# A change to a kernel

A Trainium2 kernel in Tile. Each change is traced through the code before it is run; then its result is given, and at the end why.

## The inputs

From the reference program:

~~~python
D_MODEL = 1024
BATCH = 1
SEQ = 256
DEPTH = 1
N_MEM = 256
CONV_CH = D_MODEL
CONV_WIDTH = 31
N_HEADS = 8
HEAD_DIM = D_MODEL // N_HEADS
ATTN_W = N_HEADS * HEAD_DIM
IDX_HEADS = 8
IDX_DIM = 64
TOPK_MAX = 256
Q_BLOCK = 128
X_HEADS = 4
X_HEAD_DIM = 128
X_W = X_HEADS * X_HEAD_DIM
D_FF = 4 * D_MODEL
EPS = 1e-6
IN_SIZES = (CONV_CH, CONV_CH, ATTN_W, ATTN_W, ATTN_W, IDX_HEADS * IDX_DIM, IDX_DIM, IDX_HEADS, D_MODEL, D_MODEL)
IN_WIDTH = sum(IN_SIZES)
kernel_name = "hybrid_conformer_dsa_gated_block"
_drawn_inputs = setup_inputs
def setup_inputs(seed: int = 0) -> dict:
    key = jax.random.key(seed)
    ks = jax.random.split(key, 24)
    f32 = jnp.float32
    def w(k, shape, fan_in):
        return jax.random.normal(k, shape, f32) * (fan_in ** -0.5)
    def gain(k, shape):
        return 1.0 + 0.02 * jax.random.normal(k, shape, f32)
    def bias(k, shape):
        return 0.02 * jax.random.normal(k, shape, f32)
    return {
        "x": jax.random.normal(ks[0], (BATCH, SEQ, D_MODEL), f32),
        "mem": jax.random.normal(ks[1], (BATCH, N_MEM, D_MODEL), f32),
        "norm_mix_g": gain(ks[2], (DEPTH, D_MODEL)),
        "w_in": w(ks[3], (DEPTH, D_MODEL, IN_WIDTH), D_MODEL),
        "b_gate": bias(ks[4], (DEPTH, 2 * D_MODEL)),
        "conv_w": w(ks[5], (DEPTH, CONV_WIDTH, CONV_CH), CONV_WIDTH),
        "conv_b": bias(ks[6], (DEPTH, CONV_CH)),
        "conv_ln_g": gain(ks[7], (DEPTH, CONV_CH)),
        "conv_ln_b": bias(ks[8], (DEPTH, CONV_CH)),
        "w_conv_out": w(ks[9], (DEPTH, CONV_CH, D_MODEL), CONV_CH),
        "w_attn_out": w(ks[10], (DEPTH, ATTN_W, D_MODEL), ATTN_W),
        "w_mix_out": w(ks[11], (DEPTH, D_MODEL, D_MODEL), D_MODEL),
        "norm_x_g": gain(ks[12], (DEPTH, D_MODEL)),
        "norm_mem_g": gain(ks[13], (DEPTH, D_MODEL)),
        "wx_q": w(ks[14], (DEPTH, D_MODEL, X_W), D_MODEL),
        "wx_kv": w(ks[15], (DEPTH, D_MODEL, 2 * X_W), D_MODEL),
        "wx_o": w(ks[16], (DEPTH, X_W, D_MODEL), X_W),
        "norm_ffn_g": gain(ks[17], (DEPTH, D_MODEL)),
        "w_ff1": w(ks[18], (DEPTH, D_MODEL, D_FF), D_MODEL),
        "w_ff2": w(ks[19], (DEPTH, D_FF, D_MODEL), D_FF),
        "norm_final_g": gain(ks[20], (D_MODEL,)),
    }
def setup_inputs(seed=0):
    import zlib
    import numpy as np
    out = dict(_drawn_inputs(seed))
    spreads = {}
    factors = {'norm_mix_g': 3.263,
     'b_gate': 8.0,
     'conv_b': 3.866,
     'conv_ln_g': 7.228,
     'conv_ln_b': 8.0,
     'norm_x_g': 8.0,
     'norm_mem_g': 8.0,
     'norm_ffn_g': 9.772,
     'norm_final_g': 8.86}
    for name, (base, spread) in spreads.items():
        noise = np.random.default_rng([zlib.crc32(name.encode()), seed]).standard_normal(out[name].shape)
        drawn = base * np.exp(spread * noise) if base else spread * noise
        out[name] = __import__('jax').numpy.asarray(drawn.astype(out[name].dtype))
    for name, factor in factors.items():
        out[name] = (out[name] * factor).astype(out[name].dtype)
    return out
~~~

## The kernel

This version passes the check below.

~~~python
from contextlib import ExitStack
import concourse.bass as bass
import concourse.tile as tile
from concourse import mybir
from concourse.masks import make_identity
from concourse._compat import with_exitstack
F32 = mybir.dt.float32
F32R = mybir.dt.float32r
BF16 = mybir.dt.bfloat16
AF = mybir.ActivationFunctionType
ALU = mybir.AluOpType
AX = mybir.AxisListType
PSUM = bass.MemoryType.PSUM
P = 128
D = 1024
S = 256
KT = D // P
EPS = 1e-6
TAPS = 31
NH = 8
HD = 128
XH = 4
K_TOP = 64
IDX_SCALE = float((8 ** -0.5) * (64 ** -0.5))
ATT_SCALE = float(HD ** -0.5)
NEG_FILL = -1.0e38
NEG_TAKEN = -3.4e38
NEG_BIAS = -1.0e30
STREAM = (
    [("conv", i) for i in range(4)]
    + [("qi", i) for i in range(2)]
    + [("ki", 0)]
    + [("conv", i) for i in range(4, 8)]
    + [("gc", i) for i in range(4)]
    + [("ga", i) for i in range(4)]
    + [("v", i) for i in range(4)]
    + [(n, i) for i in range(4) for n in ("q", "k")]
    + [("xk", i) for i in range(2)]
    + [("ao", i) for i in range(4)]
    + [("xv", i) for i in range(2)]
    + [("co", i) for i in range(4)]
    + [("mix", i) for i in range(4)]
    + [("xq", i) for i in range(2)]
    + [("xo", i) for i in range(2)]
    + [("f1", 0), ("f1", 1)]
    + [(n, i) for i in range(14) for n, i in (("f1", i + 2), ("f2", i))]
    + [("f2", 14), ("f2", 15)]
)
INDEX = {c: n for n, c in enumerate(c for c in STREAM if c[0] != "ki")}
NK = 72
N_CHUNK = KT * S
HALVES = 6
EARLY = (3,)
WHOLE = (("conv", 0), )
class Counted:
    def __init__(self, engine, price):
        self.engine, self.price, self.total = engine, price, 0.0
    def __getattr__(self, name):
        fn = getattr(self.engine, name)
        def call(*args, **kwargs):
            out = kwargs["out"] if "out" in kwargs else args[0]
            n = 1
            for d in out.shape[1:]:
                n *= d
            self.total += self.price(n, args, kwargs)
            return fn(*args, **kwargs)
        return call
def pe_price(n, args, kwargs):
    return n / 2.4 * (1 if args[1].dtype == F32R else 4) + 3
def dve_price(n, args, kwargs):
    pointer = any(isinstance(a, bass.AP) and a.shape[-1] == 1 for a in list(args[2:]) + list(kwargs.values()))
    return n / 0.96 + (125 if pointer else 70)
@with_exitstack
def block_kernel(ctx, tc, x, xt, mem, memt, wst, wki, vecs, convw, out):
    nc = tc.nc
    ctx.enter_context(tc.manual_schedule())
    pe = Counted(nc.tensor, pe_price)
    dve = Counted(nc.vector, dve_price)
    act = nc.scalar.activation
    cst = ctx.enter_context(tc.tile_pool(name="cst", bufs=1))
    big = ctx.enter_context(tc.tile_pool(name="big", bufs=1))
    raws = ctx.enter_context(tc.tile_pool(name="raws", bufs=3))
    highs = ctx.enter_context(tc.tile_pool(name="highs", bufs=HALVES))
    lows = ctx.enter_context(tc.tile_pool(name="lows", bufs=HALVES))
    work = ctx.enter_context(tc.tile_pool(name="work", bufs=2))
    small = ctx.enter_context(tc.tile_pool(name="small", bufs=4))
    psum = ctx.enter_context(tc.tile_pool(name="psum", bufs=2, space=PSUM))
    def t8(name, dt=F32, shape=(P, KT, S)):
        return big.tile(list(shape), dt, tag="t8", bufs=12, name=name)
    def w2(name, dt=F32, shape=(P, 512)):
        return work.tile(list(shape), dt, tag="w2", bufs=8, name=name)
    def bank(tag, bufs, name):
        return psum.tile([P, 512], F32, tag=tag, bufs=bufs, name=name)
    def ps_mm(name):
        return bank("mm", 2, name)
    def ps_acc(name):
        return bank("acc", 4, name)
    def ps_aux(name):
        return bank("aux", 2, name)
    prepared, whole = {}, {}
    nload = [0]
    high_jobs, low_jobs = [], []
    def load(parts=1):
        if nload[0] >= len(STREAM):
            return
        c = nload[0]
        nload[0] += 1
        key = STREAM[c]
        raw = t8(f"raw{c}", F32, (P, N_CHUNK)) if c in EARLY else raws.tile([P, N_CHUNK], F32, tag="raw", name=f"raw{c}")
        n = KT * NK if key[0] == "ki" else N_CHUNK
        src = wki if key[0] == "ki" else wst[INDEX[key]]
        for q in range(parts):
            ns = slice(q * n // parts, (q + 1) * n // parts)
            nc.sync.dma_start(raw[:, ns], src[:, ns])
        if key in WHOLE:
            whole[key] = raw.rearrange("p (k n) -> p k n", k=2 * KT)
            return
        parts = 1 if key[0] == "ki" else 2
        for q in range(parts):
            ns = slice(q * n // parts, (q + 1) * n // parts)
            high_jobs.append(lambda ns=ns, q=q, last=q == parts - 1: high(key, c, raw, ns, q, last))
    def high(key, c, raw, ns, q, last):
        n = ns.stop - ns.start
        hi = highs.tile([P, N_CHUNK // 2], F32R, tag="hi", name=f"hi{c}_{q}")[:, :n]
        lo = lows.tile([P, N_CHUNK // 2], F32R, tag="lo", name=f"lo{c}_{q}")[:, :n]
        act(hi, raw[:, ns], AF.Copy)
        def low():
            dve.tensor_tensor(out=lo, in0=raw[:, ns], in1=hi.bitcast(F32), op=ALU.subtract)
            prepared[(*key, q)] = (hi, lo)
            if last and c not in EARLY:
                load()
        low_jobs.append(low)
    def split_high():
        if high_jobs and nsplit[0] - nused[0] < HALVES - 1:
            nsplit[0] += 1
            high_jobs.pop(0)()
    def split_low():
        if low_jobs:
            low_jobs.pop(0)()
    nsplit, nused = [0], [0]
    def weights(kind, i, half, kt):
        key = (kind, i, half)
        while key not in prepared:
            split_high()
            split_low()
        nused[0] += 1
        return [w.rearrange("p (k n) -> p k n", k=kt) for w in prepared.pop(key)]
    chains, fill, turn, done = [], [], [0], []
    def split_ahead():
        split_low()
        split_high()
    def tick():
        for c in list(chains):
            if next(c, "end") == "end":
                chains.remove(c)
        while (len(fill) > 1 or (fill and (len(done) > 5 or nused[0] < 5))) and dve.total < pe.total:
            fill_one()
        dve.total = max(dve.total, pe.total - 2000)
    def fill_one():
        q = fill[turn[0] % min(2, len(fill))]
        turn[0] += 1
        q.pop(0)()
        if not q:
            fill.remove(q)
    def finish(chain):
        while chain in chains:
            tick()
    def start(gen):
        chains.append(gen)
        return gen
    def split(hi, lo, src):
        act(hi, src, AF.Copy)
        dve.tensor_tensor(out=lo, in0=src, in1=hi.bitcast(F32), op=ALU.subtract)
    def mm3(ps, ah, al, bh, bl, start, stop):
        pe.matmul(ps, ah, bh, start=start, stop=False)
        pe.matmul(ps, ah, bl, start=False, stop=False)
        pe.matmul(ps, al, bh, start=False, stop=stop)
    def tile_b(ps, w, x2, kts=range(KT)):
        ps = ps[: w[0].shape[2]]
        for kt in kts:
            mm3(ps[:, :S], w[0][:, kt, :], w[1][:, kt, :], x2[0][:, kt, :], x2[1][:, kt, :], kt == 0, kt == KT - 1)
    def form_b(kind, i, x2, after):
        for ct in range(2):
            w = weights(kind, i, ct, KT)
            split_ahead()
            ps = ps_mm(f"ps_{kind}{i}{ct}")
            tile_b(ps, w, x2)
            after(2 * i + ct, ps[:, :S])
            tick()
    def form_b_late(kind, i, x2, after, late=1):
        ws, banks = [], []
        for ct in range(2):
            ws.append(weights(kind, i, ct, KT))
            split_ahead()
            banks.append(ps_mm(f"ps_{kind}{i}{ct}")[:, :S])
            tile_b(banks[ct], ws[ct], x2, range(KT - late))
        for ct in range(2):
            tile_b(banks[ct], ws[ct], x2, range(KT - late, KT))
            after(2 * i + ct, banks[ct])
            tick()
    def copy_to(dst):
        return lambda ct, ps: act(dst[:, ct, :], ps, AF.Copy)
    x_rm = t8("x_rm", F32, (P, 2, D))
    for rb in range(2):
        nc.sync.dma_start(x_rm[:, rb, :], x[rb * P : (rb + 1) * P, :])
    vec = cst.tile([P, 80], F32, name="vec")
    nc.gpsimd.dma_start(vec, vecs)
    bgc, bga, cvb, lng, lnb, g_mix, g_mem, g_x, g_ffn, g_out = (vec[:, 8 * j : 8 * j + 8] for j in range(10))
    cw = cst.tile([P, KT, TAPS], F32, name="cw")
    for parts in (2, 2, 1):
        load(parts)
    nc.sync.dma_start(cw, convw.rearrange("p (k t) -> p k t", k=KT))
    for c in EARLY:
        load()
    zero = w2("zero")
    nc.vector.memset(zero, 0.0)
    zero_r = cst.tile([P, 512], F32R, name="zero_r")
    nc.vector.tensor_copy(zero_r, zero)
    ident = cst.tile([P, P], F32, name="ident")
    make_identity(nc, ident)
    half = cst.tile([P, 2], F32, name="half")
    nc.gpsimd.memset(half, -0.5)
    onesd = cst.tile([P, P], F32, name="onesd")
    nc.gpsimd.memset(onesd, 1.0 / D)
    kiz = cst.tile([P, 2, S], F32, name="kiz")
    nc.gpsimd.memset(kiz, 0.0)
    nc.scalar.activation(half, half, AF.Sigmoid, bias=0.0, scale=0.0)
    nc.gpsimd.memset(half, -0.5)
    ps = ps_aux("ps_warm")
    for j in range(10):
        nc.tensor.matmul(ps, zero_r[:, :P], zero_r, start=True, stop=True)
    def power(ms, name):
        rs = small.tile([P, 2], F32, tag="rs", name=f"rs_{name}")
        nc.gpsimd.tensor_tensor(out=rs, in0=ms, in1=half, op=ALU.pow)
        return rs
    def row_square(src, rb, ss):
        junk = w2(f"junk_{src.name if hasattr(src, 'name') else ''}{rb}", BF16, (P, D))
        act(junk, src[:, rb, :], AF.Square, accum_out=ss[:, rb : rb + 1])
    def rsqrt(sums, name):
        ps = ps_aux(f"ps_{name}")
        for rb in range(2):
            pe.matmul(ps[:, 2 * rb : 2 * rb + 2], sums[:, rb * P : rb * P + P], onesd[:, :2], start=True, stop=True)
        ms = small.tile([P, 2], F32, tag="ms", name=f"ms_{name}")
        dve.tensor_scalar(ms, ps[:, :4].rearrange("p (r t) -> p r t", r=2)[:, :, 0], EPS, None, ALU.add)
        return power(ms, name)
    def spread(cols, name):
        ps = ps_aux(f"ps_{name}")
        for rb in range(2):
            pe.transpose(ps[:, rb * P : rb * P + P], cols[:, rb : rb + 1].to_broadcast([P, P]), ident)
        return ps[:, :S]
    def scaled_parts(hi, lo, src, gain):
        act(hi, src, AF.Copy, scale=gain)
        dve.scalar_tensor_tensor(out=lo, in0=src, scalar=gain, in1=hi.bitcast(F32), op0=ALU.mult, op1=ALU.subtract)
    n2 = t8("n_h", F32R), t8("n_l", F32R)
    n_f = t8("n_f")
    ss = small.tile([P, 2], F32, tag="ss", name="ss_n")
    ptn = [ps_acc(f"pt_n{c}") for c in range(4)]
    for rb in range(2):
        row_square(x_rm, rb, ss)
    for rb in range(2):
        ms = small.tile([P, 1], F32, tag="ms1", name=f"ms_n{rb}")
        dve.tensor_scalar(ms, ss[:, rb : rb + 1], 1.0 / D, EPS, ALU.mult, ALU.add)
        rs = small.tile([P, 1], F32, tag="rs1", name=f"rs_n{rb}")
        nc.gpsimd.tensor_tensor(out=rs, in0=ms, in1=half[:, 0:1], op=ALU.pow)
        dve.tensor_scalar(x_rm[:, rb, :], x_rm[:, rb, :], rs[:, 0:1], None, ALU.mult)
        for kt in range(KT):
            pe.transpose(ptn[kt // 2][:, (kt % 2) * S + rb * P : (kt % 2) * S + rb * P + P],
                         x_rm[:, rb, kt * P : kt * P + P], ident)
    for kt in range(KT):
        act(n_f[:, kt, :], ptn[kt // 2][:, (kt % 2) * S : (kt % 2) * S + S], AF.Copy, scale=g_mix[:, kt : kt + 1])
    for c in range(4):
        cs = slice(2 * c, 2 * c + 2)
        split(n2[0][:, cs, :], n2[1][:, cs, :], n_f[:, cs, :])
    split_high()
    split_low()
    split_high()
    pe.total = dve.total = 0.0
    mem2 = t8("mem_h", F32R), t8("mem_l", F32R)
    rs_m = cst.tile([P, 2], F32, name="rs_m")
    mrb = cst.tile([P, S], F32, name="mrb")
    def memory():
        mem_rm = t8("mem_rm", F32, (P, 2, D))
        mem_t = t8("mem_t")
        nc.sync.dma_start(mem_rm, mem.rearrange("(r p) d -> p r d", p=P))
        nc.sync.dma_start(mem_t, memt)
        yield
        yield
        yield
        ss = small.tile([P, 2], F32, tag="ss", name="ss_m")
        for rb in range(2):
            row_square(mem_rm, rb, ss)
            yield
        dve.tensor_scalar(ss, ss, 1.0 / D, EPS, ALU.mult, ALU.add)
        nc.gpsimd.tensor_tensor(out=rs_m, in0=ss, in1=half, op=ALU.pow)
        yield
        act(mrb, spread(rs_m, "mrb"), AF.Copy)
        for kt in range(KT):
            scaled_parts(mem2[0][:, kt, :], mem2[1][:, kt, :], mem_t[:, kt, :], g_mem[:, kt : kt + 1])
            yield
    u = t8("u")
    acc = t8("acc")
    usum = cst.tile([P, S], F32, tag="sums", bufs=2, name="usum")
    def tap(t, s):
        def go():
            j = TAPS - 1 - s
            if s == 0:
                act(acc[:, t, :], u[:, t, :], AF.Identity, scale=cw[:, t, j : j + 1], bias=cvb[:, t : t + 1])
            else:
                dve.scalar_tensor_tensor(out=acc[:, t, s:], in0=u[:, t, : S - s], scalar=cw[:, t, j : j + 1],
                                         in1=acc[:, t, s:], op0=ALU.mult, op1=ALU.add)
            if s == TAPS - 1:
                done.append(t)
                if len(done) == KT:
                    start(layer_norm())
                if len(done) > 1:
                    nc.gpsimd.tensor_tensor(out=usum, in0=usum if len(done) > 2 else acc[:, done[0], :],
                                            in1=acc[:, t, :], op=ALU.add)
        return go
    def conv_tile(i, half):
        key = ("conv", i)
        w = weights("conv", i, half, KT) if key not in WHOLE else None
        split_ahead()
        ps = ps_mm(f"ps_conv{i}{half}")
        if w:
            tile_b(ps, w, n2)
        else:
            for kt in range(KT):
                pe.matmul(ps[:, :S], whole[key][:, half * KT + kt, :], n_f[:, kt, :], start=kt == 0, stop=kt == KT - 1)
        return ps
    def conv_in(i):
        psg = conv_tile(i, 0)
        sg = w2(f"sg{i}", F32, (P, S))
        act(sg, psg[:, :S], AF.Sigmoid)
        tick()
        psa = conv_tile(i, 1)
        dve.tensor_tensor(out=u[:, i, :], in0=psa[:, :S], in1=sg, op=ALU.mult)
        tick()
        tap(i, 0)()
        fill.append([tap(i, s) for s in range(1, TAPS)])
        if ("conv", i) in WHOLE:
            load()
    for i in range(4):
        conv_in(i)
        if i == 1:
            start(memory())
    qi_t = t8("qi_t", F32, (P, 4, S))
    for i in range(2):
        form_b("qi", i, n2, copy_to(qi_t))
    wk = weights("ki", 0, 0, KT)
    split_ahead()
    ps = ps_mm("ps_ki")
    tile_b(ps, wk, n2)
    for j in range(2):
        act(kiz[j * 64 : j * 64 + 64, j, :], ps[:64, :S], AF.Copy)
    wi_t = w2("wi_t", F32, (P, S))
    act(wi_t[64:NK, :], ps[64:NK, :S], AF.Copy, scale=IDX_SCALE)
    tick()
    wi = cst.tile([P, 2, 8], F32, name="wi")
    bias = [cst.tile([P, P * (qb + 1)], F32, name=f"bias{qb}") for qb in range(2)]
    def causal(t, qb, value):
        tail = t[:, qb * P :]
        nc.gpsimd.affine_select(out=tail, in_=tail, pattern=[[-1, P]], compare_op=ALU.is_ge, fill=value,
                                base=0, channel_multiplier=1)
    def choose(qb, score):
        def turn(r):
            def go():
                m8 = small.tile([P, 8], F32, tag="m8", name=f"m8_{qb}_{r}")
                dve.max(out=m8, in_=score)
                dve.match_replace(out=score, in_to_replace=m8, in_values=score, imm_value=NEG_TAKEN)
            return go
        def mask():
            dve.tensor_scalar(bias[qb], score, -3.3e38, NEG_BIAS, ALU.is_gt, ALU.mult)
            causal(bias[qb], qb, NEG_BIAS)
        return [turn(r) for r in range(K_TOP // 8)] + [mask]
    def index_scores():
        ps = ps_aux("ps_wi")
        for rb in range(2):
            pe.transpose(ps[:, rb * 8 : rb * 8 + 8], wi_t[64:NK, rb * P : rb * P + P], ident[64:NK, 64:NK])
        dve.tensor_copy(wi, ps[:, :16].rearrange("p (r h) -> p r h", r=2))
        for qb in range(2):
            nk = P * (qb + 1)
            score = cst.tile([P, nk], F32, name=f"score{qb}")
            for hp in range(4):
                ps = ps_acc(f"ps_idx{qb}{hp}").rearrange("p (j n) -> p j n", j=2)
                pe.matmul(ps[:, :, :nk], qi_t[:, hp, qb * P : qb * P + P], kiz[:, :, :nk], start=True, stop=True)
                rl = w2(f"rl{qb}{hp}", F32, (P, 2, S))
                act(rl[:, :, :nk], ps[:, :, :nk], AF.Relu)
                yield
                for j in range(2):
                    h = 2 * hp + j
                    if h == 0:
                        dve.tensor_scalar(score, rl[:, j, :nk], wi[:, qb, 0:1], None, ALU.mult)
                    else:
                        dve.scalar_tensor_tensor(out=score, in0=rl[:, j, :nk], scalar=wi[:, qb, h : h + 1], in1=score,
                                                 op0=ALU.mult, op1=ALU.add)
            causal(score, qb, NEG_FILL)
            yield
            fill.insert(0, choose(qb, score))
    start(index_scores())
    for i in range(4, 8):
        conv_in(i)
    gc_t, ga_t = t8("gc_t"), t8("ga_t")
    for kind, dst, b in (("gc", gc_t, bgc), ("ga", ga_t, bga)):
        for i in range(4):
            form_b(kind, i, n2,
                   lambda ct, ps: act(dst[:, ct, :], ps, AF.Sigmoid, bias=b[:, ct : ct + 1]))
    def form_a(kind, hf, x2, dst, scale):
        accs = [ps_acc(f"ps_{kind}{hf}{rb}") for rb in range(2)]
        for q in range(4):
            wh, wl = weights(kind, 2 * hf + q // 2, q % 2, 2)
            split_ahead()
            for rb in range(2):
                rows = slice(rb * P, rb * P + P)
                for k in range(2):
                    kt = 2 * q + k
                    mm3(accs[rb], x2[0][:, kt, rows], x2[1][:, kt, rows], wh[:, k, :], wl[:, k, :],
                        kt == 0, kt == KT - 1)
                if q == 3:
                    act(dst[:, rb, hf * 512 : hf * 512 + 512], accs[rb], AF.Copy, scale=scale[rb])
            tick()
    v_rm = t8("v_rm", F32, (P, 2, D))
    for hf in range(2):
        form_a("v", hf, n2, v_rm, (1.0, 1.0))
    u2 = []
    table = small.tile([P, 1], F32, tag="table", name="table")
    nc.gpsimd.memset(table, 0.0)
    def layer_norm():
        u2.extend((t8("u_h", F32R), t8("u_l", F32R)))
        yield
        yield
        mub = ps_acc("ps_mub")[:, :S]
        pe.matmul(mub, onesd, usum, start=True, stop=True)
        mub_s = w2("mub_s", F32, (P, S))
        act(mub_s, mub, AF.Copy)
        yield
        mub = mub_s.unsqueeze(1).to_broadcast([P, 2, S])
        vs = w2("vs", F32, (P, 2, S))
        pairs = [slice(2 * c, 2 * c + 2) for c in range(4)]
        for c, cs in enumerate(pairs):
            dve.tensor_tensor(out=acc[:, cs, :], in0=acc[:, cs, :], in1=mub, op=ALU.subtract)
            sq = vs if c == 0 else w2(f"sq_vr{c}", F32, (P, 2, S))
            act(sq, acc[:, cs, :], AF.Square)
            if c > 1:
                dve.tensor_tensor(out=vs, in0=vs, in1=before, op=ALU.add)
            before = sq
            if c % 2:
                yield
        dve.tensor_tensor(out=vs, in0=vs, in1=before, op=ALU.add)
        dve.tensor_tensor(out=vs[:, 0, :], in0=vs[:, 0, :], in1=vs[:, 1, :], op=ALU.add)
        yield
        yield
        rs = rsqrt(vs[:, 0, :], "vr")
        yield
        while len(headed) < NH:
            yield
        act(table, table, AF.Silu)
        rsb = w2("rsb", F32, (P, S))
        act(rsb, spread(rs, "rsb"), AF.Copy)
        yield
        rsb = rsb.unsqueeze(1).to_broadcast([P, 2, S])
        for c, cs in enumerate(pairs):
            dve.tensor_tensor(out=acc[:, cs, :], in0=acc[:, cs, :], in1=rsb, op=ALU.mult)
            for t in (2 * c, 2 * c + 1):
                act(acc[:, t, :], acc[:, t, :], AF.Silu, scale=lng[:, t : t + 1], bias=lnb[:, t : t + 1])
            if c > 0:
                parts_of(pairs[c - 1])
            if c % 2:
                yield
        parts_of(pairs[3])
    def parts_of(cs):
        dve.tensor_copy(u2[0][:, cs, :], acc[:, cs, :])
        dve.tensor_tensor(out=u2[1][:, cs, :], in0=acc[:, cs, :], in1=u2[0][:, cs, :].bitcast(F32), op=ALU.subtract)
    o2 = t8("o_h", F32R), t8("o_l", F32R)
    parts = (slice(0, P), slice(P, 3 * P))
    def head(h, q, k):
        yield
        ps = ps_aux(f"ps_s{h}")
        pe.matmul(ps[:, 0:P], q[:, 0:P], k[:, 0:P], start=True, stop=True)
        pe.matmul(ps[:, P : 3 * P], q[:, P:S], k, start=True, stop=True)
        t = w2(f"att_t{h}", F32, (P, 3 * P))
        mx = small.tile([P, 2], F32, tag="mx", name=f"mx{h}")
        sm = small.tile([P, 2], F32, tag="sm", name=f"sm{h}")
        for qb in range(2):
            dve.tensor_tensor_reduce(out=t[:, parts[qb]], in0=ps[:, parts[qb]], in1=bias[qb], scale=1.0,
                                     scalar=-3.0e38, op0=ALU.add, op1=ALU.max, accum_out=mx[:, qb : qb + 1])
        dve.tensor_scalar(mx, mx, -ATT_SCALE, None, ALU.mult)
        yield
        p = w2(f"att_p{h}", F32, (P, 3 * P))
        for qb in range(2):
            act(p[:, parts[qb]], t[:, parts[qb]], AF.Exp, bias=mx[:, qb : qb + 1], scale=ATT_SCALE,
                accum_out=sm[:, qb : qb + 1])
        yield
        dve.reciprocal(sm, sm)
        yield
        for qb in range(2):
            act(p[:, parts[qb]], p[:, parts[qb]], AF.Copy, scale=sm[:, qb : qb + 1])
        yield
        pt = ps_aux(f"ps_pt{h}")
        for j in range(3):
            pe.transpose(pt[:, j * P : j * P + P], p[:, j * P : j * P + P], ident)
        ptr = w2(f"ptr{h}", F32, (P, 3 * P))
        act(ptr, pt[:, : 3 * P], AF.Copy)
        yield
        po = ps_acc(f"ps_o{h}")
        hs = slice(h * HD, h * HD + HD)
        pe.matmul(po[:, 0:P], v_rm[:, 0, hs], ptr[:, 0:P], start=True, stop=True)
        pe.matmul(po[:, P:S], v_rm[:, 0, hs], ptr[:, P : 2 * P], start=True, stop=False)
        pe.matmul(po[:, P:S], v_rm[:, 1, hs], ptr[:, 2 * P : 3 * P], start=False, stop=True)
        split(o2[0][:, h, :], o2[1][:, h, :], po[:, :S])
        headed.append(h)
    heads, headed = [], []
    def qk(name):
        return big.tile([P, 2, S], F32, tag="qk", bufs=4, name=name)
    for i in range(4):
        q, k = qk(f"q{i}"), qk(f"k{i}")
        form_b("q", i, n2, lambda ct, ps: act(q[:, ct % 2, :], ps, AF.Copy))
        def after_k(ct, ps):
            act(k[:, ct % 2, :], ps, AF.Copy)
            heads.append(start(head(ct, q[:, ct % 2, :], k[:, ct % 2, :])))
        form_b("k", i, n2, after_k)
    kv = t8("kv", F32, (P, 2, XH * S))
    kx = kv[:, 0, :].rearrange("p (h n) -> p h n", h=XH)
    vx = kv[:, 1, :].rearrange("p (r n) -> p r n", r=2)
    for i in range(2):
        form_b("xk", i, mem2,
               copy_to(kx))
    for c in heads:
        finish(c)
    ya = t8("ya")
    for i in range(4):
        form_b("ao", i, o2, copy_to(ya))
    form_a("xv", 0, mem2, vx, (rs_m[:, 0:1], rs_m[:, 1:2]))
    while fill:
        fill_one()
    while chains:
        tick()
    h_t = t8("h_t")
    nc.sync.dma_start(h_t, xt)
    m2 = t8("mix_h", F32R), t8("mix_l", F32R)
    low_due = []
    def gated(ct, ps):
        dve.tensor_tensor(out=gc_t[:, ct, :], in0=ps, in1=gc_t[:, ct, :], op=ALU.mult)
        dve.tensor_tensor(out=gc_t[:, ct, :], in0=gc_t[:, ct, :], in1=ga_t[:, ct, :], op=ALU.add)
        act(m2[0][:, ct, :], gc_t[:, ct, :], AF.Copy)
        if low_due:
            low_due.pop()()
        low_due.append(lambda: dve.tensor_tensor(out=m2[1][:, ct, :], in0=gc_t[:, ct, :],
                                                 in1=m2[0][:, ct, :].bitcast(F32), op=ALU.subtract))
        if ct < KT - 1:
            gate_branch(ct + 1)
    def gate_branch(ct):
        dve.tensor_tensor(out=ga_t[:, ct, :], in0=ya[:, ct, :], in1=ga_t[:, ct, :], op=ALU.mult)
    gate_branch(0)
    for i in range(4):
        form_b("co", i, u2, gated)
    low_due.pop()()
    class Squares:
        def __init__(self, name):
            self.name, self.due, self.sums = name, [], w2(f"sums_{name}", F32, (P, 2, S))
        def pair(self, ct):
            src = h_t[:, ct : ct + 2, :]
            if ct == 0:
                act(self.sums, src, AF.Square)
                return
            sq = w2(f"sq_{self.name}{ct}", F32, (P, 2, S))
            act(sq, src, AF.Square)
            if ct < KT - 2:
                self.due.append(lambda: dve.tensor_tensor(out=self.sums, in0=self.sums, in1=sq, op=ALU.add))
            else:
                self.last = sq
        def add(self):
            if self.due:
                self.due.pop()()
        def rsqrt(self, ps):
            self.add()
            for src, first in ((self.sums, True), (self.last, False)):
                for rb in range(2):
                    for j in range(2):
                        pe.matmul(ps[rb], src[:, j, rb * P : rb * P + P], onesd[:, :2], start=first and j == 0,
                                  stop=not first and j == 1)
            ms = small.tile([P, 2], F32, tag="ms", name=f"ms_{self.name}")
            for rb in range(2):
                dve.tensor_scalar(ms[:, rb : rb + 1], ps[rb][:, 0:1], EPS, None, ALU.add)
            return power(ms, self.name)
    def residual(x2, g):
        def go(ct, ps):
            if ct == 3:
                dve.tensor_tensor(out=kx, in0=kx, in1=mrb.unsqueeze(1).to_broadcast([P, XH, S]), op=ALU.mult)
            dve.tensor_tensor(out=h_t[:, ct, :], in0=ps, in1=h_t[:, ct, :], op=ALU.add)
            scaled_parts(x2[0][:, ct, :], x2[1][:, ct, :], h_t[:, ct, :], g[:, ct : ct + 1])
            if ct % 2 == 1:
                sq_x.pair(ct - 1)
            else:
                sq_x.add()
        return go
    sq_x = Squares("cx")
    c2 = t8("cx_h", F32R), t8("cx_l", F32R)
    for i in range(4):
        (form_b_late if i == 0 else form_b)("mix", i, m2, residual(c2, g_x))
    sc = small.tile([P, 2], F32, tag="sc", name="sc")
    nsc = small.tile([P, 2], F32, tag="nsc", name="nsc")
    ox2 = t8("ox_h", F32R, (P, XH, S)), t8("ox_l", F32R, (P, XH, S))
    qx = t8("qx", F32, (P, XH, S))
    def cross_scale():
        rs = sq_x.rsqrt([ps_acc(f"ps_cx{rb}")[:, :2] for rb in range(2)])
        yield
        dve.tensor_scalar(sc, rs, ATT_SCALE, None, ALU.mult)
        dve.tensor_scalar(nsc, rs, -ATT_SCALE, None, ALU.mult)
    def cross_head(h):
        yield
        ps = ps_acc(f"ps_xs{h}").rearrange("p (r n) -> p r n", r=2)
        for rb in range(2):
            pe.matmul(ps[:, rb, :], qx[:, h, rb * P : rb * P + P], kx[:, h, :], start=True, stop=True)
        mx = small.tile([P, 2], F32, tag="mx", name=f"xmx{h}")
        dve.tensor_reduce(out=mx, in_=ps, axis=AX.X, op=ALU.max)
        dve.tensor_tensor(out=mx, in0=mx, in1=nsc, op=ALU.mult)
        sm = small.tile([P, 2], F32, tag="sm", name=f"xsm{h}")
        p = w2(f"xp{h}", F32, (P, 2, S))
        for rb in range(2):
            act(p[:, rb, :], ps[:, rb, :], AF.Exp, bias=mx[:, rb : rb + 1], scale=sc[:, rb : rb + 1],
                accum_out=sm[:, rb : rb + 1])
        yield
        dve.reciprocal(sm, sm)
        for rb in range(2):
            dve.tensor_scalar(p[:, rb, :], p[:, rb, :], sm[:, rb : rb + 1], None, ALU.mult)
        yield
        pt = ps_aux(f"ps_xpt{h}").rearrange("p (k n) -> p k n", k=2)
        for rb in range(2):
            for kb in range(2):
                pe.transpose(pt[:, kb, rb * P : rb * P + P], p[:, rb, kb * P : kb * P + P], ident)
        ptr = w2(f"xptr{h}", F32, (P, 2, S))
        act(ptr, pt, AF.Copy)
        yield
        po = ps_aux(f"ps_xo{h}")
        for kb in range(2):
            pe.matmul(po[:, :S], vx[:, kb, h * HD : h * HD + HD], ptr[:, kb, :], start=kb == 0, stop=kb == 1)
        split(ox2[0][:, h, :], ox2[1][:, h, :], po[:, :S])
    heads = []
    def after_xq(ct, ps):
        act(qx[:, ct, :], ps, AF.Copy)
        heads.append(start(cross_head(ct)))
    start(cross_scale())
    for i in range(2):
        (form_b_late if i == 0 else form_b)("xq", i, c2, after_xq)
    tick()
    tick()
    banks_of = {}
    def open_banks(name):
        banks = [ps_acc(f"ps_{name}{c}") for c in range(4)]
        for b in banks:
            pe.matmul(b, zero_r[:, :P], zero_r, start=True, stop=False)
        banks_of.update({ct: banks[ct // 2].rearrange("p (j n) -> p j n", j=2) for ct in range(KT)})
        return [banks[ct // 2][:, (ct % 2) * S : (ct % 2) * S + S] for ct in range(KT)]
    def form_c(kind, i, dst, x2, ks):
        for k in range(2):
            w = weights(kind, i, k, 1)
            split_ahead()
            for ct in range(KT):
                cs = slice(ct * P, ct * P + P)
                mm3(dst[ct], w[0][:, 0, cs], w[1][:, 0, cs], x2[0][:, ks + k, :], x2[1][:, ks + k, :], False, False)
            tick()
    def form_c_last(kind, i, dst, x2, ks, after):
        w = [weights(kind, i, k, 1) for k in range(2)]
        for ct in range(KT):
            if ct % 4 == 0:
                split_ahead()
            cs = slice(ct * P, ct * P + P)
            for k in range(2):
                mm3(dst[ct], w[k][0][:, 0, cs], w[k][1][:, 0, cs], x2[0][:, ks + k, :], x2[1][:, ks + k, :],
                    False, k == 1 and ct % 2 == 1)
            if ct % 2 == 1:
                after(ct - 1)
            if ct % 4 == 3:
                tick()
    f2 = t8("ff_h", F32R), t8("ff_l", F32R)
    dst = open_banks("xo")
    form_c("xo", 0, dst, ox2, 0)
    finish(heads[3])
    lows_of = []
    sq_f = Squares("ff")
    def xo_residual(ct):
        cs = slice(ct, ct + 2)
        dve.tensor_tensor(out=h_t[:, cs, :], in0=banks_of[ct], in1=h_t[:, cs, :], op=ALU.add)
        for t in (ct, ct + 1):
            act(f2[0][:, t, :], h_t[:, t, :], AF.Copy, scale=g_ffn[:, t : t + 1])
        sq_f.pair(ct)
        if lows_of:
            lows_of.pop()()
        def low():
            for t in (ct, ct + 1):
                dve.scalar_tensor_tensor(out=f2[1][:, t, :], in0=h_t[:, t, :], scalar=g_ffn[:, t : t + 1],
                                         in1=f2[0][:, t, :].bitcast(F32), op0=ALU.mult, op1=ALU.subtract)
            sq_f.add()
        lows_of.append(low)
    form_c_last("xo", 1, dst, ox2, 2, xo_residual)
    lows_of.pop()()
    r2b = cst.tile([P, S], F32, name="r2b")
    def ff_scale():
        rs = sq_f.rsqrt([ps_aux(f"ps_ff{rb}")[:, :2] for rb in range(2)])
        yield
        r2 = small.tile([P, 2], F32, tag="r2", name="r2")
        dve.tensor_tensor(out=r2, in0=rs, in1=rs, op=ALU.mult)
        act(r2b, spread(r2, "r2b"), AF.Copy)
        scaled.append(True)
    scaled = []
    start(ff_scale())
    def activation(ps, ct, sh, sl):
        t = w2(f"ft{ct}", F32, (P, S))
        act(t, ps, AF.Relu)
        yield
        while not scaled:
            yield
        t2 = w2(f"ft2{ct}", F32, (P, S))
        dve.tensor_tensor(out=t2, in0=t, in1=r2b, op=ALU.mult)
        dve.tensor_tensor(out=t, in0=t2, in1=t, op=ALU.mult)
        split(sh, sl, t)
    def ff1(c):
        parts = t8(f"fs{c}", F32R, (P, 4, S))
        jobs = []
        form_b("f1", c, f2, lambda ct, ps: jobs.append(
            start(activation(ps, ct, parts[:, ct % 2, :], parts[:, 2 + ct % 2, :]))))
        return parts[:, :2, :], parts[:, 2:, :], jobs
    pending = [ff1(0), ff1(1)]
    dst = open_banks("ff")
    sq_o = Squares("fin")
    hg = t8("hg")
    def scale_out(ct):
        for t in (ct, ct + 1):
            act(hg[:, t, :], h_t[:, t, :], AF.Copy, scale=g_out[:, t : t + 1])
    def last_residual(ct):
        cs = slice(ct, ct + 2)
        dve.tensor_tensor(out=h_t[:, cs, :], in0=banks_of[ct], in1=h_t[:, cs, :], op=ALU.add)
        sq_o.pair(ct)
        if ct > 0:
            scale_out(ct - 2)
        if ct > 2:
            sq_o.add()
    for c in range(16):
        if c < 14:
            pending.append(ff1(c + 2))
        sh, sl, jobs = pending.pop(0)
        for job in jobs:
            finish(job)
        if c < 15:
            form_c("f2", c, dst, (sh, sl), 0)
        else:
            form_c_last("f2", c, dst, (sh, sl), 0, last_residual)
    scale_out(6)
    rb = spread(sq_o.rsqrt([ps_aux(f"ps_fin{rb}")[:, :2] for rb in range(2)]), "finb")
    rb_s = w2("rb_s", F32, (P, S))
    act(rb_s, rb, AF.Copy)
    for c in (3, 0, 1, 2):
        cs = slice(2 * c, 2 * c + 2)
        eng, by = (nc.gpsimd, rb_s) if c == 3 else (dve, rb)
        eng.tensor_tensor(out=hg[:, cs, :], in0=hg[:, cs, :], in1=by.unsqueeze(1).to_broadcast([P, 2, S]),
                          op=ALU.mult)
    for c in (0, 1, 3, 2):
        cs = slice(2 * c, 2 * c + 2)
        nc.sync.dma_start(out[:, cs, :], hg[:, cs, :])
def _stream(np, w):
    w_in = w["w_in"]
    a, g, q, k, v, qi = (w_in[:, o : o + n] for o, n in
                         ((0, D), (D, D), (2 * D, D), (3 * D, D), (4 * D, D), (5 * D, 512)))
    gc, ga = w_in[:, 5704 : 5704 + D], w_in[:, 6728 : 6728 + D]
    def cols(m, i):
        return m[:, i * 256 : i * 256 + 256].reshape(KT, P, 2, P).transpose(2, 0, 1, 3).reshape(2 * KT, P, P)
    def quarter(m, i, nkt):
        hf, kq = divmod(i, nkt // 4)
        return m[kq * 512 : kq * 512 + 512, hf * 512 : hf * 512 + 512].reshape(4, P, 512)
    out = np.empty((len(INDEX), P, KT * S), np.float32)
    for (kind, i), n in INDEX.items():
        if kind == "conv":
            c = cols(np.concatenate([g[:, i * P : i * P + P], a[:, i * P : i * P + P]], 1), 0)
        elif kind == "v":
            c = quarter(v, i, 8)
        elif kind == "xv":
            c = quarter(w["wx_kv"][:, 512:], i, 8)
        elif kind == "xo":
            c = w["wx_o"][i * 256 : i * 256 + 256].reshape(2, P, D)
        elif kind == "f2":
            c = w["w_ff2"][i * 256 : i * 256 + 256].reshape(2, P, D)
        else:
            m = {"qi": qi, "q": q, "k": k, "gc": gc, "ga": ga, "ao": w["w_attn_out"], "co": w["w_conv_out"], "mix": w["w_mix_out"],
                 "xk": w["wx_kv"][:, :512], "xq": w["wx_q"], "f1": w["w_ff1"]}[kind]
            c = cols(m, i)
        out[n] = c.transpose(1, 0, 2).reshape(P, KT * S)
    ki, wi = w_in[:, 5632:5696], w_in[:, 5696:5704]
    ki = np.concatenate([ki, wi], 1).reshape(KT, P, NK).transpose(1, 0, 2).reshape(P, KT * NK)
    return out, np.ascontiguousarray(ki)
def kernel(**inputs):
    import numpy as np
    import concourse.bacc as bacc
    from concourse.bass_utils import run_bass_kernel_spmd
    w = {n: np.asarray(a) for n, a in inputs.items()}
    w = {n: (a[0] if n != "norm_final_g" else a) for n, a in w.items()}
    wst, wki = _stream(np, w)
    def cols(v):
        return v.reshape(-1, P).T
    def feature_major(m):
        return np.ascontiguousarray(m.reshape(S, KT, P).transpose(2, 1, 0))
    vecs = np.ascontiguousarray(np.concatenate([cols(w[n]) for n in (
        "b_gate", "conv_b", "conv_ln_g", "conv_ln_b", "norm_mix_g", "norm_mem_g", "norm_x_g", "norm_ffn_g",
        "norm_final_g")], 1))
    convw = np.ascontiguousarray(w["conv_w"].reshape(TAPS, KT, P).transpose(2, 1, 0).reshape(P, KT * TAPS))
    arrays = {"x": np.ascontiguousarray(w["x"]), "xt": feature_major(w["x"]),
              "mem": np.ascontiguousarray(w["mem"]), "memt": feature_major(w["mem"]), "wst": wst, "wki": wki,
              "vecs": vecs, "convw": convw}
    nc = bacc.Bacc("TRN2", target_bir_lowering=False, num_devices=1)
    args = [nc.dram_tensor(f"in_{n}_dram", a.shape, mybir.dt.from_np(a.dtype), kind="ExternalInput").ap()
            for n, a in arrays.items()]
    args.append(nc.dram_tensor("out_0_dram", (P, KT, S), F32, kind="ExternalOutput").ap())
    with tile.TileContext(nc) as tc:
        block_kernel(tc, *args)
    r = run_bass_kernel_spmd(nc, [{f"in_{n}_dram": a for n, a in arrays.items()}], core_ids=[0])
    out = np.asarray(r.results[0]["out_0_dram"])
    return np.ascontiguousarray(out.transpose(2, 1, 0)).reshape(1, S, D)
~~~

## The check

Each version is built for the chip and then run in the instruction-level simulator with its race detector on. The run must end, and the outputs must be finite and agree with the reference within bounds. A version can fail by a data race, a semaphore race, a deadlock, NaN or inf, wrong values, a read of memory that it has not written, or a refusal by the build. The simulator fills memory that was never written with NaN and refuses most reads of bytes that still belong to an earlier tile. Tile gives a tile its slot at its first write; tiles of one tag take their slots in the order in which the code first writes them, while other ready work may be reordered; a deadlock over slots is found when the kernel is built.

## Change 1, to the kernel above

~~~diff
--- before.py
+++ after.py
@@ -571,13 +571,16 @@
         def add(self):
             if self.due:
                 self.due.pop()()
-        def rsqrt(self, ps):
+        def fold(self, last):
             self.add()
-            for src, first in ((self.sums, True), (self.last, False)):
+            if last:
+                dve.tensor_tensor(out=self.sums, in0=self.sums, in1=self.last, op=ALU.add)
+            dve.tensor_tensor(out=self.sums[:, 0, :], in0=self.sums[:, 0, :], in1=self.sums[:, 1, :], op=ALU.add)
+        def by_row(self, ps, parts):
+            for n, part in enumerate(parts):
                 for rb in range(2):
-                    for j in range(2):
-                        pe.matmul(ps[rb], src[:, j, rb * P : rb * P + P], onesd[:, :2], start=first and j == 0,
-                                  stop=not first and j == 1)
+                    pe.matmul(ps[rb], part[:, rb * P : rb * P + P], onesd[:, :2], start=n == 0,
+                              stop=n == len(parts) - 1)
             ms = small.tile([P, 2], F32, tag="ms", name=f"ms_{self.name}")
             for rb in range(2):
                 dve.tensor_scalar(ms[:, rb : rb + 1], ps[rb][:, 0:1], EPS, None, ALU.add)
@@ -602,12 +605,16 @@
     ox2 = t8("ox_h", F32R, (P, XH, S)), t8("ox_l", F32R, (P, XH, S))
     qx = t8("qx", F32, (P, XH, S))
     def cross_scale():
-        rs = sq_x.rsqrt([ps_acc(f"ps_cx{rb}")[:, :2] for rb in range(2)])
+        rs = sq_x.by_row([ps_acc(f"ps_cx{rb}")[:, :2] for rb in range(2)], [sq_x.sums[:, 0, :]])
         yield
         dve.tensor_scalar(sc, rs, ATT_SCALE, None, ALU.mult)
         dve.tensor_scalar(nsc, rs, -ATT_SCALE, None, ALU.mult)
+        scale_x.append(True)
+    scale_x = []
     def cross_head(h):
         yield
+        while not scale_x:
+            yield
         ps = ps_acc(f"ps_xs{h}").rearrange("p (r n) -> p r n", r=2)
         for rb in range(2):
             pe.matmul(ps[:, rb, :], qx[:, h, rb * P : rb * P + P], kx[:, h, :], start=True, stop=True)
@@ -639,6 +646,7 @@
     def after_xq(ct, ps):
         act(qx[:, ct, :], ps, AF.Copy)
         heads.append(start(cross_head(ct)))
+    sq_x.fold(True)
     start(cross_scale())
     for i in range(2):
         (form_b_late if i == 0 else form_b)("xq", i, c2, after_xq)
@@ -683,24 +691,28 @@
         dve.tensor_tensor(out=h_t[:, cs, :], in0=banks_of[ct], in1=h_t[:, cs, :], op=ALU.add)
         for t in (ct, ct + 1):
             act(f2[0][:, t, :], h_t[:, t, :], AF.Copy, scale=g_ffn[:, t : t + 1])
-        sq_f.pair(ct)
         if lows_of:
             lows_of.pop()()
         def low():
             for t in (ct, ct + 1):
                 dve.scalar_tensor_tensor(out=f2[1][:, t, :], in0=h_t[:, t, :], scalar=g_ffn[:, t : t + 1],
                                          in1=f2[0][:, t, :].bitcast(F32), op0=ALU.mult, op1=ALU.subtract)
-            sq_f.add()
         lows_of.append(low)
     form_c_last("xo", 1, dst, ox2, 2, xo_residual)
     lows_of.pop()()
     r2b = cst.tile([P, S], F32, name="r2b")
     def ff_scale():
-        rs = sq_f.rsqrt([ps_aux(f"ps_ff{rb}")[:, :2] for rb in range(2)])
-        yield
-        r2 = small.tile([P, 2], F32, tag="r2", name="r2")
-        dve.tensor_tensor(out=r2, in0=rs, in1=rs, op=ALU.mult)
-        act(r2b, spread(r2, "r2b"), AF.Copy)
+        for ct in range(0, KT, 2):
+            sq_f.pair(ct)
+            if ct == 4:
+                yield
+            sq_f.add()
+        sq_f.fold(True)
+        yield
+        ms = ps_aux("ps_ff_ms")[:, :S]
+        pe.matmul(ms, onesd, sq_f.sums[:, 0, :], start=True, stop=True)
+        dve.tensor_scalar(r2b, ms, EPS, None, ALU.add)
+        dve.reciprocal(r2b, r2b)
         scaled.append(True)
     scaled = []
     start(ff_scale())
@@ -717,7 +729,7 @@
     def ff1(c):
         parts = t8(f"fs{c}", F32R, (P, 4, S))
         jobs = []
-        form_b("f1", c, f2, lambda ct, ps: jobs.append(
+        (form_b if c else form_b_late)("f1", c, f2, lambda ct, ps: jobs.append(
             start(activation(ps, ct, parts[:, ct % 2, :], parts[:, 2 + ct % 2, :]))))
         return parts[:, :2, :], parts[:, 2:, :], jobs
     pending = [ff1(0), ff1(1)]
@@ -746,7 +758,9 @@
         else:
             form_c_last("f2", c, dst, (sh, sl), 0, last_residual)
     scale_out(6)
-    rb = spread(sq_o.rsqrt([ps_aux(f"ps_fin{rb}")[:, :2] for rb in range(2)]), "finb")
+    sq_o.fold(False)
+    parts = (sq_o.sums[:, 0, :], sq_o.last[:, 0, :], sq_o.last[:, 1, :])
+    rb = spread(sq_o.by_row([ps_aux(f"ps_fin{rb}")[:, :2] for rb in range(2)], parts), "finb")
     rb_s = w2("rb_s", F32, (P, S))
     act(rb_s, rb, AF.Copy)
     for c in (3, 0, 1, 2):
~~~

### Trace

**1. Hunks, in order.**
- `Squares.rsqrt` becomes `fold(last)` and `by_row(ps, parts)`. It touches the w2 tiles `sums` and `last`, the `ps` banks and tag `ms`.
- `cross_scale` calls `by_row` on two acc banks with one part, and sets the new flag `scale_x`. `cross_head` spins on that flag.
- `sq_x.fold(True)` comes before `start(cross_scale())`.
- `xo_residual` and its `low` lose `sq_f.pair` and `sq_f.add`.
- `ff_scale` computes the squares itself. It uses one aux bank `ps_ff_ms` [128,256] and writes `r2b` on VectorE. Tag `r2` and a transpose spread disappear.
- `ff1(0)` uses `form_b_late`.
- The tail uses `sq_o.fold(False)` and three parts. The outer name `parts` is rebound.

**2. sq_x sums.** In `residual`, ct=1 calls `pair(0)`, which writes `sums`. ct=3 queues the add of sq2 and ct=4 pops it. ct=5 queues sq4 and ct=6 pops it. ct=7 calls `pair(6)`, which sets `self.last`. `fold(True)` then finds `due` empty, adds `last`, and adds half 1 into half 0. Half 0 holds all eight feature tiles. `by_row` with one part gives `start=n == 0` true and `stop=n == 0` true, one complete group per bank. Each matmul contracts 128 partitions with 1/D, which is the old quantity.

**3. Can the `scale_x` loop spin for ever, or delay a head past its reader?** The chain list has `cross_scale` ahead of the heads. Tick 1 emits `by_row`, and head 0 takes its first yield. Tick 2 writes `sc` and `nsc` and appends the flag, then head 0 finds the flag set and emits its scores. Head 0 reaches `split(ox2...)` in tick 5. Head 1 joined before tick 2, so it gets there in tick 6. The ticks before `form_c("xo", 0, ...)` are four from xq and two explicit, six in all. Columns 0 and 1 of `ox2` are therefore written before they are read. Columns 2 and 3 are covered by `finish(heads[3])`; head 2 is one step ahead of head 3. `scale_x = []` runs before any generator is advanced.

**4. f2 after the removed calls.** `xo_residual(6)` pops the low of ct=4 and queues its own, which `lows_of.pop()()` after the form runs. All eight tiles of `f2[1]` are written before `ff1(0)`. The removed calls wrote only sq_f's tiles.

**5. ff_scale by trips.**
- Tick 1: ct=0 writes `sums`, with nothing due. ct=2 writes sq2 and `add` folds it in. ct=4 writes sq4, then yields.
- Tick 2: `add` folds in sq4. ct=6 sets `last`, and its `add` is empty. `fold(True)` adds `last` and the halves.
- Tick 3: matmul, `r2b`, flag.

`h_t` was completed by `xo_residual` and is next written in `last_residual`, so every square reads final data. Each queued lambda holds the `sq` of its own `pair` call, so a late pop reads the right tile.

**6. Value and legality of r2b.** `pe.matmul(ms, onesd, sq_f.sums[:, 0, :], ...)` has K=128, M=128, N=256, which is 1 KiB in one bank. Every output partition gets the mean square per token, so no spread is needed. `tensor_scalar` reads one PSUM input and writes SBUF fp32. `dve.reciprocal(r2b, r2b)` then gives 1/(ms+eps), the square of the old rs. `activation` forms t·r2b·t, which is relu(z)²·rs². The price function sees `args[0]` as output and an empty `args[2:]`.

**7. Who reads r2b before it is written?** `activation` loops on `while not scaled`. The flag is appended after the reciprocal is emitted, and `ff_scale` stands ahead of the jobs in `chains`. In tick 3 job 0 emits its multiply after the write. Tile sees that dependency and supplies the semaphore.

**8. w2 slots, eight of them.** First writes run sums_ff, sq2, sq4, ft0 (tick 1), sq6, ft1 (tick 2), then job 0's t2, job 1's t2 and ft2 (tick 3). The ninth wants a slot that an earlier tile has released. The last read of sums_ff is the `ms` matmul, emitted earlier in tick 3, and that matmul depends only on earlier instructions. The last read of sq2 is in tick 1. No cycle. Under `sq_x`, `last` is released earlier than before.

**9. form_b_late for ff1(0).** It holds both mm banks, and each is read by `act(t, ps, AF.Relu)` in the tick right after its `after`. The next mm tile, in ff1(1), comes after both. Before the last kt it also holds two weight halves. Does that exceed the six slots of `hi` and `lo`? The two `split_ahead` calls made during conv 0 lift `nsplit - nused` from 2 to 4. After that one use is paid by one split, and in `form_c_last` two by two. At level 4, two held halves plus four ahead make six. If the level were 5, a seventh split would wait only for the late matmuls on ws[0]. Those need ws[0], `f2` and an open bank, all produced by instructions earlier than the blocked one. It would be a stall, not a cycle.

**10. Banks opened together.** The two mm groups have their own banks, so neither start flag clears the other's bits. `by_row` runs n outside and rb inside, interleaving two groups. They too sit in separate banks, and the Trainium skill puts the clear of the first matmul on one 2 KiB bank only.

**11. Tail.** In `last_residual`, ct=2 queues sq2. ct=4 queues sq4 and pops it. ct=6 sets `last` and pops sq2. `fold(False)` finds nothing due and adds the halves of `sums`. The three parts sums0, last0 and last1 have start at n=0 and stop at n=2, so everything is counted once. `spread` then asks for a third aux tile, whose slot frees when `tensor_scalar` has read bank 0. That read needs only finished groups.

**12. Rebinding `parts`.** `head` reads the outer `parts` as slices. All head generators ended at `finish(c)`, long before. `load`, `high` and `ff1` have their own locals, and the lambda in `ff1` binds the local one. No caller of the removed method remains; `layer_norm` calls the free function `rsqrt`.

**13. VectorE neighbours.** The in-place folds have two SBUF inputs, both starting at partition 0, so no quadrant mismatch. Their read-after-write on the same engine is a tracked tile dependency.

**14. Weighing.** No fault was found. The riskiest new access is the tick 3 read of `sq_f.sums[:, 0, :]` with the squares now computed across yields. It is closed by `sq_f.fold(True)`, emitted in tick 2 after the last `pair`. The next riskiest is weight slots under `form_b_late`, closed by the count in step 9. The forecast is that the version passes.

Verdict before the run: it passes the check (chance of passing: 92 in 100).

### Result

The version passed the check.

## Why change 1 passed

A near version read memory that it had not written, or went out of bounds:

~~~text
RuntimeError: Attempt to read data for sbuf tensor nsc_3661 (id: 393) accessed memory that's uninitialized
~~~

From that version to this one:

~~~diff
--- before.py
+++ after.py
@@ -606,12 +606,14 @@
     qx = t8("qx", F32, (P, XH, S))
     def cross_scale():
-        sq_x.fold(True)
-        yield
         rs = sq_x.by_row([ps_acc(f"ps_cx{rb}")[:, :2] for rb in range(2)], [sq_x.sums[:, 0, :]])
         yield
         dve.tensor_scalar(sc, rs, ATT_SCALE, None, ALU.mult)
         dve.tensor_scalar(nsc, rs, -ATT_SCALE, None, ALU.mult)
+        scale_x.append(True)
+    scale_x = []
     def cross_head(h):
         yield
+        while not scale_x:
+            yield
         ps = ps_acc(f"ps_xs{h}").rearrange("p (r n) -> p r n", r=2)
         for rb in range(2):
@@ -645,4 +647,5 @@
         act(qx[:, ct, :], ps, AF.Copy)
         heads.append(start(cross_head(ct)))
+    sq_x.fold(True)
     start(cross_scale())
     for i in range(2):
~~~

It could most easily have broken at `dve.tensor_tensor(out=mx, in0=mx, in1=nsc, op=ALU.mult)`, because `nsc` is written by another generator, `cross_scale`. Head 0 is started just before tick 1, takes its first `yield` there, and wants `nsc` in tick 2. Here `sq_x.fold(True)` stands before `start(cross_scale())`, so tick 1 emits `by_row` and tick 2 emits `sc` and `nsc`. `cross_scale` precedes every head in `chains`, so these writes are emitted before head 0's read. `while not scale_x:` also holds any head until both writes have been emitted.

In the near version, `sq_x.fold(True)` and a `yield` came first inside `cross_scale`. Its three steps were the fold, `by_row`, and the writes in tick 3. Head 0, with no flag to test, emitted its read in tick 2. The message names `nsc` as uninitialized, and the line above is its only reader.

The deciding rule comes from the code: a dependency can hold a read only for a write already emitted, and the chain order together with the count of yields fixes that order. The old kernel was protected by its two-step `cross_scale`. Moving the fold out restores that count by itself. The flag without the move is not run; by the code it would delay head 0 to tick 3.

On a chip. No chip run of this version is shown, and a pass in the simulator leaves that open.

The trace in hindsight. The forecast was right. Step 3 decided it: it ran the ticks for `cross_scale` against head 0 and found `sc` and `nsc` written in tick 2 ahead of the read. Recounted, head 0 splits in tick 5, head 1 in tick 6, and six ticks precede `form_c("xo", 0, dst, ox2, 0)`. One detail is false, without effect on the verdict: step 12 gives `high` its own local `parts`, but `high` neither binds nor reads that name; the argument holds for `load` and `ff1`. Step 14 ranked the `sq_f.sums` read as riskiest, while the near version shows that `nsc` was at least as exposed; step 3 had already closed it. The result settles, for the build and the simulator, the doubts about w2 slots in step 8 and weight slots in step 9.

To carry over. When a change adds or moves a `yield` in a generator that writes a value other generators read, count the ticks of both in chain order, and look for a flag or a position in the chain that puts the write first.
